# Four-layer modulated network alternating low-rank attention layers and spatial gating layers

A Trainium2 kernel in raw Bass for eight cores, and a series of changes to it. Each change is traced through the code, then its result is given.

Each layer normalises its input into the transposed array `A`, multiplies it by weights loaded into a ring of four buffers `W0` to `W3`, and finishes with a gated output projection. TensorE runs matmuls and transposes into eight PSUM banks, ScalarE and VectorE evacuate and normalise them, the Pool queue loads weights, and the `sp` queue moves most of the other data. `AR` is divided by hand into weight buffers, slabs and small rows, and parts of it are reused under several names. Ordering comes from `Tok` objects: an operation waits for the earlier accesses recorded in the tokens that it names in `r`, `w` and `wp`. `tok_split` and `tok_join` pass these records on when bytes change from one name to another.

## The kernel

This version passes the check below. Parts that the changes do not touch are left out, as marked.

~~~python
import numpy as np
from contextlib import ExitStack
import concourse.bass as bass
import concourse.mybir as mybir
from concourse.bass_utils import run_bass_kernel_spmd
F32 = mybir.dt.float32
BF16 = mybir.dt.bfloat16
AF = mybir.ActivationFunctionType
ALU = mybir.AluOpType
AX = mybir.AxisListType
S = 2048
D = 2048
DEPTH = 4
EPS = 1e-6
NEG = -30000.0
CE = ("pe", "act", "dve", "pool")
class Tok:
    __slots__ = ("name", "w", "r", "closed", "pr", "psum", "at", "hold")
    ALL = []
    def __init__(self, name, psum=False):
        self.name = name
        self.psum = psum
        self.reset()
        Tok.ALL.append(self)
    def reset(self):
        self.w = {}
        self.r = {}
        self.pr = {}
        self.closed = False
        self.at = 0
        self.hold = 0
def _merge(d, s):
    for k, v in s.items():
        if d.get(k, 0) < v:
            d[k] = v
class Prog:
    NS = 8
    def __init__(self, nc, es):
        self.nc = nc
        self.hook = None
        self.sem = {e: es.enter_context(nc.semaphore("s_" + e)) for e in CE}
        self.cnt = {e: 0 for e in CE}
        self.dq = ("sp", "pool", "act")
        self.dsem = {q: [es.enter_context(nc.semaphore("d_%s%d" % (q, i))) for i in range(self.NS)] for q in self.dq}
        self.reset()
    def reset(self):
        self.cnt = {e: 0 for e in CE}
        self.dval = {q: [0] * self.NS for q in self.dq}
        self.dnext = {q: 0 for q in self.dq}
        self.stream = {e: [] for e in ("pe", "act", "dve", "pool", "sp")}
        self.pend = {e: ([], [], []) for e in CE}
        self.pendset = {e: set() for e in CE}
        self.nops = 0
    def semh(self, key):
        if isinstance(key, tuple):
            return self.dsem[key[0]][key[1]]
        return self.sem[key]
    def _publish(self, r, w, wp, key, val):
# ... lines 59 to 67 left out
        for t in wp:
# ... lines 69 to 73 left out
            else:
                if t.w.get(key, 0) < val:
                    t.w[key] = val
    def op(self, eng, fn, r=(), w=(), wp=(), sig=True, dma=False, wl=False):
        if not wl:
            self.nops += 1
            for t in (*r, *w, *wp):
                t.at = self.nops
            for t in (*w, *wp):
                if t.hold:
# ... lines 84 to 115 left out
        if eng == "pe":
            waits.pop("pe", None)
        elif xs:
            ownv = 0
            for t in r:
# ... lines 121 to 130 left out
            else:
                waits.pop(eng, None)
        if dma:
            q = eng
# ... lines 135 to 176 left out
def build(depth=DEPTH, stop=None):
    Tok.ALL = []
    nc = bass.Bass("TRN2", target_bir_lowering=False)
    def din(name, shape, dt=F32):
        return nc.dram_tensor(name, list(shape), dt, kind="ExternalInput").ap()
    def dscr(name, shape, dt):
        return nc.dram_tensor(name, list(shape), dt).ap()
# ... lines 184 to 206 left out
    out = nc.dram_tensor("out", [S, D], F32, kind="ExternalOutput").ap()
    XS = [dscr("XA", [S, D], F32), dscr("XB", [S, D], F32)]
    MROW = dscr("MROW", [12, D], F32)
    QN = dscr("QN", [8, 128, S], BF16)
    QR = dscr("QR", [4, 128, S], BF16)
    KN = dscr("KN", [8, 128, S], BF16)
    VA = dscr("VA", [S, 1024], BF16)
    BQ = dscr("BQ", [8, 128, S], BF16)
    BK = dscr("BK", [8, 128, S], BF16)
    BV = dscr("BV", [S, 1024], BF16)
    GT = dscr("GT", [S, D], BF16)
    UG = dscr("UG", [16, 128, S], BF16)
    VR = dscr("VR", [S, D], F32)
    es = ExitStack()
    with es:
        def sb(name, shape, dt):
            return es.enter_context(nc.sbuf_tensor(name, list(shape), dt))
        A = sb("A", [128, 16 * 2048], BF16)
        A3 = A[:].rearrange("p (k t) -> p k t", t=2048)
        AR = sb("AR", [128, 142 * 512], BF16)
        WB = [AR[:, 8192 * i:8192 * (i + 1)] for i in range(4)]
        SL = [AR[:, 32768 + 4096 * i:32768 + 4096 * (i + 1)] for i in range(8)]
        HB = [AR[:, 65536 + 2048 * i:65536 + 2048 * (i + 1)] for i in range(2)]
        row = AR[0:1, 69632:70656].bitcast(F32)
        brow = AR[0:1, 70656:71680].bitcast(F32)
        grow = AR[0:1, 71680:72704].bitcast(F32)
        PS = es.enter_context(nc.psum_tensor("PS", [128, 4096], F32))
        identb = sb("identb", [128, 128], BF16)
        onesb = sb("onesb", [128, 128], BF16)
        onesf = sb("onesf", [128, 128], F32)
        csT = sb("csT", [128, 16], BF16)
        ccol_t = AR[:, 71680:71712].bitcast(F32)
        crep_t = sb("crep_t", [128, 16], F32)
        lng_t = AR[:, 69632 + 256:69632 + 288].bitcast(F32)
        lnb_t = AR[:, 69632 + 288:69632 + 320].bitcast(F32)
        st = sb("st", [128, 60], F32)
        P = Prog(nc, es)
        A_t = [[Tok("A%d_%d" % (k, t)) for t in range(16)] for k in range(16)]
        WB_t = [Tok("WB%d" % i) for i in range(4)]
        H_t = [Tok("H%d" % i) for i in range(16)]
        HB_t = [Tok("HB%d" % i) for i in range(2)]
        PS_t = [Tok("PS%d" % i, psum=True) for i in range(8)]
        c_t = Tok("consts")
        st_t = [Tok("st%d" % i) for i in range(5)]
        row_t = Tok("row")
        brow_t = Tok("brow")
        grow_t = Tok("grow")
# ... lines 254 to 266 left out
        def H(i):
            return SL[i // 2][:, (i % 2) * 2048:(i % 2) * 2048 + 2048]
        def H32(i):
            return H(i).bitcast(F32)
        def Fs(j):
            return SL[j].bitcast(F32)
        def F_t(j):
            return [H_t[2 * j], H_t[2 * j + 1]]
        def bank(b):
            return PS[:, b * 512:(b + 1) * 512]
        def Ag(k, g):
            return A_t[k][4 * g:4 * g + 4]
        def mm(o, lhsT, rhs, start, stop, r, w, sig):
            P.op("pe", lambda e: e.matmul(o, lhsT, rhs, start=start, stop=stop), r=r, w=w, sig=sig)
        def act(o, i, func, r, w=(), wp=(), bias=None, scale=None, accum=None):
            kw = {}
            if bias is not None:
                kw["bias"] = bias
            if scale is not None:
                kw["scale"] = scale
            if accum is not None:
                kw["accum_out"] = accum
            P.op("act", lambda e: e.activation(out=o, in_=i, func=func, **kw), r=r, w=w, wp=wp)
        def ts(eng, o, i, s1, s2, op0, op1, r, w=(), wp=()):
            if s2 is None:
                P.op(eng, lambda e: e.tensor_scalar(o, i, s1, None, op0), r=r, w=w, wp=wp)
            else:
                P.op(eng, lambda e: e.tensor_scalar(o, i, s1, s2, op0, op1), r=r, w=w, wp=wp)
        def stt(eng, o, i0, sc, i1, op0, op1, r, w=(), wp=()):
            P.op(eng, lambda e: e.scalar_tensor_tensor(o, i0, sc, i1, op0, op1), r=r, w=w, wp=wp)
        def tt(eng, o, i0, i1, op, r, w=(), wp=()):
            P.op(eng, lambda e: e.tensor_tensor(o, i0, i1, op), r=r, w=w, wp=wp)
        def cp(eng, o, i, r, w=(), wp=()):
            P.op(eng, lambda e: e.tensor_copy(o, i), r=r, w=w, wp=wp)
        def recip(o, i, r, w=(), wp=()):
            P.op("dve", lambda e: e.reciprocal(o, i), r=r, w=w, wp=wp)
        def mset(eng, o, val, w=(), wp=()):
            P.op(eng, lambda e: e.memset(o, val), w=w, wp=wp)
        def dma(q, o, i, r=(), w=(), wp=(), slow=False):
            if slow:
                P.op(q, lambda e: e.dma_start(out=o, in_=i, allow_slow_non_contiguous=True), r=r, w=w, wp=wp, dma=True)
            else:
                P.op(q, lambda e: e.dma_start(out=o, in_=i), r=r, w=w, wp=wp, dma=True)
        def chk(name):
            if stop == name:
                raise _Stop()
        rr = {"bank": 0, "fm": 0, "w": 0, "st": 0, "b6": 0, "mod": 0}
        def nb():
            b = rr["bank"] % 8
            rr["bank"] += 1
            return b
        def nfm():
            b = 4 * (rr["fm"] % 2)
            rr["fm"] += 1
            return b
        plan = {"bufs": [], "fns": [], "ready": [], "k": 0, "issued": 0}
        WBUF = {"W%d" % i: (WB[i], [WB_t[i]]) for i in range(4)}
        WBUF["V2"] = (AR[:, 32768:40960], [H_t[k] for k in range(0, 4)])
        WBUF["V3"] = (AR[:, 40960:49152], [H_t[k] for k in range(4, 8)])
        def wpump(force=-1):
            while plan["issued"] < len(plan["fns"]):
                j = plan["issued"]
                if j > force and P.nops < plan["ready"][j]:
                    return
                plan["issued"] += 1
                plan["fns"][j]()
        def wload_generic(buf, issue_fn):
            k = plan["k"]
            plan["k"] += 1
            if P.hook is None:
                plan["fns"].append(issue_fn)
                plan["ready"].append(max(t.at for t in WBUF[buf][1]))
                issue_fn()
            elif plan["issued"] <= k:
                wpump(k)
        def ring():
            rr["w"] += 1
            return "W%d" % ((rr["w"] - 1) % 4)
        def wload(src, nkc, ncols, bufcols=None, col_off=0, buf=None):
            bufcols = bufcols or ncols
            buf = buf or ring()
            ap, toks = WBUF[buf]
            view = ap[:, 0:nkc * bufcols].rearrange("p (k c) -> p k c", c=bufcols)
            def issue():
                P.op("pool", lambda e: e.dma_start(out=view[:, :, col_off:col_off + ncols], in_=src.rearrange("(k p) c -> p k c", p=128)),
                     w=toks, dma=True, wl=True)
            wload_generic(buf, issue)
            return view, toks
        def consts():
            dma("pool", identb[:], ident_d[:, :], w=[c_t])
            mset("dve", onesb[:], 1.0, wp=[c_t])
            mset("dve", onesf[:], 1.0, wp=[c_t])
            dma("sp", ccol_t, ccol[:, :], w=[grow_t])
            dma("sp", crep_t[:], crep[:, :], wp=[c_t])
            act(csT[:], ccol_t, AF.Silu, r=[grow_t], wp=[c_t])
        mod_seq = [(0, cg) for cg in (4, 5, 6, 7, 0, 1, 2, 3, 8, 9, 10, 11)] + [(l, cg) for l in (1, 2, 3) for cg in range(12)]
        def mod_pre(n):
            if n >= len(mod_seq):
                return
            l, cg = mod_seq[n]
            c0 = (cg % 4) * 512
            dma("sp", brow, b_mod[l:l + 1, cg * 512:(cg + 1) * 512], w=[brow_t])
            if cg // 4 == 1:
                dma("sp", grow, g_pre[l:l + 1, c0:c0 + 512], w=[grow_t])
            elif cg // 4 == 2:
                dma("sp", grow, g_post[l:l + 1, c0:c0 + 512], w=[grow_t])
        def mod_group(l, cg, b=None):
            n = rr["mod"]
            assert mod_seq[n] == (l, cg)
            rr["mod"] += 1
            if n == 0:
                mod_pre(0)
# ... lines 379 to 386 left out
            if kind == 1:
                stt("dve", row, row, 1.0, grow, ALU.add, ALU.mult, r=[row_t, grow_t], w=[row_t])
            elif kind == 2:
                tt("dve", row, row, grow, ALU.mult, r=[row_t, grow_t], w=[row_t])
            m = l * 3 + kind
            dma("sp", MROW[m:m + 1, c0:c0 + 512], row, r=[row_t], wp=[M_t[m]])
            mod_pre(n + 1)
        tail = []
        def later(toks, fn):
            for t in toks:
                t.hold += 1
            def go():
                for t in toks:
                    t.hold -= 1
                fn()
            return go
        def tick():
            keep = []
            for n, fn in tail:
                if n <= 1:
                    fn()
                else:
                    keep.append((n - 1, fn))
            tail[:] = keep
        def b6():
            rr["b6"] += 1
            return (rr["b6"] - 1) % 6
        def tail_flush():
            for n, fn in tail:
                fn()
            tail[:] = []
        def rep_load(j, m):
            dma("sp", Fs(j), MROW[m:m + 1, :].broadcast_to([128, D]), r=[M_t[m]], w=F_t(j))
        def norm_stages(l_out, l_next, Xprev, Xnext):
            AR_, BR_ = 6, 7
            cols = {}
            def xs(t_):
                return 3 + t_ % 3
            def ys(t_):
                return 1 + t_ % 2
            def load(t_):
                dma("sp", Fs(xs(t_)), Xprev[t_ * 128:(t_ + 1) * 128, :], r=[X_t[id(Xprev)][t_]], w=F_t(xs(t_)))
            def newst(t_):
                si = rr["st"] % 5
                rr["st"] += 1
                cols[t_] = (si, si * 12)
            def s1(t_):
                si, c = cols[t_]
                s_ = [st_t[si]]
                y, x = Fs(ys(t_)), Fs(xs(t_))
                P.op("dve", lambda e: e.tensor_reduce(st[:, c + 4:c + 5], st[:, c:c + 4], AX.X, ALU.add), r=s_, w=s_)
                act(st[:, c + 5:c + 6], st[:, c + 4:c + 5], AF.Sqrt, r=s_, w=s_, bias=EPS, scale=1.0 / D)
                recip(st[:, c + 6:c + 7], st[:, c + 5:c + 6], r=s_, w=s_)
                stt("dve", x, y, st[:, c + 6:c + 7], x, ALU.mult, ALU.add, r=F_t(ys(t_)) + F_t(xs(t_)) + s_, w=F_t(xs(t_)))
                dma("sp", Xnext[t_ * 128:(t_ + 1) * 128, :], x, r=F_t(xs(t_)), w=[X_t[id(Xnext)][t_]])
            def s2(t_):
                si, c = cols[t_]
                s_ = [st_t[si]]
                y, x = Fs(ys(t_)), Fs(xs(t_))
                h, ht = HB[t_ % 2], HB_t[t_ % 2]
                act(h, x, AF.Square, r=F_t(xs(t_)), w=s_ + [ht], accum=st[:, c + 7:c + 8])
                act(st[:, c + 8:c + 9], st[:, c + 7:c + 8], AF.Sqrt, r=s_, w=s_, bias=EPS, scale=1.0 / D)
                recip(st[:, c + 9:c + 10], st[:, c + 8:c + 9], r=s_, w=s_)
                stt("dve", y, x, st[:, c + 9:c + 10], Fs(AR_), ALU.mult, ALU.mult, r=F_t(xs(t_)) + F_t(AR_) + s_, w=F_t(ys(t_)))
                tt("pool", h, y, Fs(BR_), ALU.add, r=F_t(ys(t_)) + F_t(BR_), w=[ht])
                ht.hold += 1
            def s3(t_):
                h, ht = HB[t_ % 2], HB_t[t_ % 2]
                ht.hold -= 1
                for q in range(2):
                    b = 6 + q
                    tp = bank(b).bitcast(BF16)
                    for j in range(8):
                        fc = 8 * q + j
                        o, i_ = tp[:, j * 128:(j + 1) * 128], h[:, fc * 128:(fc + 1) * 128]
                        P.op("pe", lambda e, o=o, i_=i_: e.transpose(o, i_, identb[:]), r=[ht, c_t], w=[PS_t[b]], sig=(j == 7))
                    dst = A3[:, 8 * q:8 * q + 8, t_ * 128:(t_ + 1) * 128]
                    src = tp.rearrange("p (c t) -> p c t", t=128)
                    act(dst, src, AF.Copy, r=[PS_t[b]], w=[A_t[8 * q + j][t_] for j in range(8)])
            def hold2(t_):
                return F_t(xs(t_)) + F_t(ys(t_)) + F_t(AR_) + F_t(BR_)
            return load, newst, s1, s2, s3, cols, hold2
        def norm0():
            rep_load(6, 1)
            rep_load(7, 0)
            load, newst, s1, s2, s3, cols, hold2 = norm_stages(None, 0, x_in, None)
            load(0)
            load(1)
            def step(t_):
                if 2 <= t_ <= 17:
                    s3(t_ - 2)
                if t_ < 16:
                    newst(t_)
                    s2(t_)
                if t_ + 2 < 16:
                    load(t_ + 2)
            return step
        def out_norm(l, w_out_l, Xprev, Xnext, make_h, bufs):
            load, newst, s1, s2, s3, cols, hold2 = norm_stages(l, l + 1, Xprev, Xnext)
            ws = []
            for cg in range(4):
                ws.append(wload(w_out_l[:, cg * 512:(cg + 1) * 512], 16, 512, buf=bufs[cg]))
            rep_load(0, l * 3 + 2)
            load(0)
            def more():
                load(1)
                if make_h:
                    rep_load(6, l * 3 + 4)
                    rep_load(7, l * 3 + 3)
            if not tail:
                more()
                more = None
            units = [(t_, cg) for cg in range(4) for t_ in (0, 1)]
            units += [(t_, cg) for t_ in range(2, 14) for cg in range(4)]
            units += [(t_, cg) for cg in range(4) for t_ in (14, 15)]
            tasks = {}
            for u, (t_, cg) in enumerate(units):
                wv, wt = ws[cg]
                if cg == 0:
                    newst(t_)
                b = b6()
                for kc in range(16):
                    mm(bank(b), A3[:, kc, t_ * 128:(t_ + 1) * 128], wv[:, kc, :], kc == 0, kc == 15,
                       r=[A_t[kc][t_]] + wt, w=[PS_t[b]], sig=(kc == 15))
                si, c = cols[t_]
                j = 1 + t_ % 2
                tt("dve", Fs(j)[:, cg * 512:(cg + 1) * 512], bank(b), Fs(0)[:, cg * 512:(cg + 1) * 512], ALU.mult,
                   r=[PS_t[b]] + F_t(0), wp=F_t(j))
                act(bank(b), bank(b), AF.Square, r=[PS_t[b]], w=[st_t[si]] if cg == 0 else [], wp=[] if cg == 0 else [st_t[si]],
                    accum=st[:, c + cg:c + cg + 1])
                if cg == 3:
                    s1(t_)
                    if make_h:
                        tasks.setdefault(u + 1, []).append(later(hold2(t_), lambda t_=t_: s2(t_)))
                        tasks.setdefault(u + 6, []).append(lambda t_=t_: s3(t_))
                    if t_ + 2 < 16:
                        tasks.setdefault(u, []).append(lambda t_=t_: load(t_ + 2))
                tick()
                if more is not None and not tail:
                    more()
                    more = None
                for fn in tasks.pop(u, []):
                    fn()
            for u in sorted(tasks):
                for fn in tasks[u]:
                    tail.append((u - 63, fn))
        def fm_unit(wv, wt, cols, nkc, rhs_fn, b, tg, M=128):
            for kc in range(nkc):
                rhs, rt = rhs_fn(kc, tg)
                mm(bank(b)[0:M, :], wv[:, kc, cols], rhs, kc == 0, kc == nkc - 1, r=wt + rt, w=[PS_t[b]], sig=(kc == nkc - 1))
            tick()
        def fm_block(wv, wt, cols, nkc, rhs_fn, b0, M=128, banks=None):
            for kc in range(nkc):
                for tg in range(4):
                    rhs, rt = rhs_fn(kc, tg)
                    b = b0 + tg
                    mm(bank(b)[0:M, :], wv[:, kc, cols], rhs, kc == 0, kc == nkc - 1, r=wt + rt, w=[PS_t[b]], sig=(kc == nkc - 1))
        def rhs_A(kc, tg):
            return A3[:, kc, tg * 512:(tg + 1) * 512], Ag(kc, tg)
        def tm_tile(t_, rhs_fn, nkc, lhs_fn):
            b = nb()
            for kc in range(nkc):
                lhsT, lt = lhs_fn(kc, t_)
                rhs, rt = rhs_fn(kc)
                mm(bank(b), lhsT, rhs, kc == 0, kc == nkc - 1, r=lt + rt, w=[PS_t[b]], sig=(kc == nkc - 1))
            return b
        def lhs_A(kc, t_):
            return A3[:, kc, t_ * 128:(t_ + 1) * 128], [A_t[kc][t_]]
        ev = {"i": 0}
        def evac_copy(o, i_, r, w=(), wp=()):
            ev["i"] += 1
            if ev["i"] % 2 == 0:
                act(o, i_, AF.Copy, r=r, w=w, wp=wp)
            else:
                cp("dve", o, i_, r=r, w=w, wp=wp)
        LRN_t = [Tok("LR%d" % k) for k in range(9)]
        RT_t = [Tok("RT%d" % i) for i in range(4)]
        def rope_tm(src, srct, ngr, t_, ta, tb, dst, rtok, wtok):
            cs_ = H32(0)[:, t_ * 64:t_ * 64 + 64]
            c_b = cs_[:, 0:32].unsqueeze(1).to_broadcast([128, 2 * ngr, 32])
            s_b = cs_[:, 32:64].unsqueeze(1).to_broadcast([128, 2 * ngr, 32])
            v3 = src.rearrange("p (g c) -> p g c", c=32)
            tt("dve", ta.rearrange("p (g c) -> p g c", c=32), v3, c_b, ALU.mult, r=srct + [H_t[0]], w=[rtok])
            tt("dve", tb.rearrange("p (g c) -> p g c", c=32), v3, s_b, ALU.mult, r=srct + [H_t[0]], wp=[rtok])
            ta4, tb4_, d4 = [z.rearrange("p (g h c) -> p g h c", h=2, c=32) for z in (ta, tb, dst)]
            tt("dve", d4[:, :, 0, :], ta4[:, :, 0, :], tb4_[:, :, 1, :], ALU.subtract, r=[rtok], w=[wtok])
            tt("dve", d4[:, :, 1, :], ta4[:, :, 1, :], tb4_[:, :, 0, :], ALU.add, r=[rtok], wp=[wtok])
        def even_layer(i, mods, pre):
            w_in = ab_w_in[i]
            tok_split(H_t[1], LRN_t[0:3])
            dma("sp", H32(0), ropecs[:, :], w=[H_t[0]])
            gq_r, gkv_r = H32(1)[:, 0:512], H32(1)[:, 512:768]
            ta_s, tb_s = H32(1)[:, 768:832], H32(1)[:, 832:896]
            dma("sp", gq_r, a_g_q[i:i + 1, :].broadcast_to([128, 512]), w=[LRN_t[0]])
            dma("sp", gkv_r, a_g_kv[i:i + 1, :].broadcast_to([128, 256]), wp=[LRN_t[0]])
            tok_split(row_t, LRN_t[3:6])
            wv, wt = wload(w_in[:, 0:512], 16, 512)
            bb_ = WBUF["W%d" % (rr["w"] % 4)]
            tok_split(bb_[1][0], LRN_t[6:9])
            wv1, wt1 = wload(w_in[:, 512:832], 16, 320)
            sets = []
            for q, rw in enumerate((AR[:, 69632:70656], bb_[0][:, 5120:6144])):
                sets.append((rw[:, 0:512], rw[:, 512:768], rw[:, 768:960], LRN_t[3 + 3 * q:6 + 3 * q]))
                mset("dve", rw[:, 768:960], 0.0, w=[sets[q][3][2]])
            bc_, bd_ = ring(), ring()
            cq_ap, cq_tk = WBUF[bc_]
            ck_ap, ck_tk = WBUF[bd_]
            cqn = [cq_ap[:, 2048 * k:2048 * k + 2048] for k in range(4)]
            ckvn = [ck_ap[:, 2048 * k:2048 * k + 2048] for k in range(2)]
            KRz = [(H(10), H_t[10]), (HB[1], HB_t[1])]
            def lr_stats(t_, bc, bk):
                cq_s, ckv_s, KT, T3 = sets[t_ % 2]
                sc = H32(1)[:, 896 + 8 * (t_ % 2):904 + 8 * (t_ % 2)]
                tk = [LRN_t[1 + t_ % 2]]
                act(cq_s, bank(bc), AF.Square, r=[PS_t[bc]], w=[T3[0]] + tk, scale=512.0 ** -0.5, accum=sc[:, 0:1])
                act(ckv_s, bank(bk)[:, 0:256], AF.Square, r=[PS_t[bk]], w=[T3[1]], wp=tk, scale=256.0 ** -0.5, accum=sc[:, 1:2])
                act(sc[:, 2:4], sc[:, 0:2], AF.Sqrt, r=tk, w=tk, bias=EPS, scale=1.0)
                recip(sc[:, 4:6], sc[:, 2:4], r=tk, w=tk)
                stt("dve", cq_s, bank(bc), sc[:, 4:5], gq_r, ALU.mult, ALU.mult, r=[PS_t[bc], LRN_t[0]] + tk, w=[T3[0]])
                stt("dve", ckv_s, bank(bk)[:, 0:256], sc[:, 5:6], gkv_r, ALU.mult, ALU.mult, r=[PS_t[bk], LRN_t[0]] + tk, w=[T3[1]])
                rope_tm(bank(bk)[:, 256:320], [PS_t[bk]], 1, t_, ta_s, tb_s, KT[:, 64:128], RT_t[0], T3[2])
            def lr_trans(t_):
                cq_s, ckv_s, KT, T3 = sets[t_ % 2]
                b = 6 + t_ % 2
                tp = bank(b).bitcast(BF16)
                srcs = [(cq_s[:, 128 * k:128 * k + 128], T3[0]) for k in range(4)]
                srcs += [(ckv_s[:, 128 * k:128 * k + 128], T3[1]) for k in range(2)]
                srcs += [(KT[:, 64:192], T3[2]), (KT[:, 0:128], T3[2])]
                for j, (i_, tk) in enumerate(srcs):
                    o = tp[:, j * 128:(j + 1) * 128]
                    P.op("pe", lambda e, o=o, i_=i_: e.transpose(o, i_, identb[:]), r=[tk, c_t], w=[PS_t[b]], sig=(j == 7))
                ts_ = slice(t_ * 128, (t_ + 1) * 128)
                act(cq_ap.rearrange("p (k t) -> p k t", t=2048)[:, :, ts_], tp[:, 0:512].rearrange("p (k t) -> p k t", t=128), AF.Copy,
                    r=[PS_t[b]], wp=cq_tk)
                act(ck_ap.rearrange("p (k t) -> p k t", t=2048)[:, :, ts_], tp[:, 512:1024].rearrange("p (k t) -> p k t", t=128), AF.Copy,
                    r=[PS_t[b]], wp=ck_tk)
            if pre is not None:
                pre(0)
                pre(1)
                pre(2)
            for t_ in range(16):
                if pre is not None:
                    pre(t_ + 3)
                bc = b6()
                for kc in range(16):
                    mm(bank(bc), A3[:, kc, t_ * 128:(t_ + 1) * 128], wv[:, kc, :], kc == 0, kc == 15,
                       r=[A_t[kc][t_]] + wt, w=[PS_t[bc]], sig=(kc == 15))
                tick()
                if t_ > 0:
                    lr_trans(t_ - 1)
                bk = b6()
                for kc in range(16):
                    mm(bank(bk)[:, 0:320], A3[:, kc, t_ * 128:(t_ + 1) * 128], wv1[:, kc, :], kc == 0, kc == 15,
                       r=[A_t[kc][t_]] + wt1, w=[PS_t[bk]], sig=(kc == 15))
                tick()
                lr_stats(t_, bc, bk)
            lr_trans(15)
            chk("g1")
            tok_join(H_t[1], LRN_t[0:3])
            tok_join(row_t, LRN_t[3:6])
            tok_join(bb_[1][0], [bb_[1][0]] + LRN_t[6:9])
            bb_[1][0].at = P.nops + 1
            for k in range(2):
                dma("sp", KRz[k][0], ck_ap[:, 4096 + 2048 * k:6144 + 2048 * k], r=ck_tk, w=[KRz[k][1]])
            wkv, wkt = wload(a_w_ukv[i], 2, 2048)
            wkv4 = wkv.rearrange("p k (h c) -> p k h c", c=256)
            bq_ = ring()
            wq4 = WBUF[bq_][0][:, 0:6144].rearrange("p (k h c) -> p k h c", k=4, c=192)
            wqt = WBUF[bq_][1]
            def wq_issue():
                P.op("pool", lambda e: e.dma_start(out=WBUF[bq_][0][:, 0:6144].rearrange("p (k c) -> p k c", c=1536), in_=a_w_uq[i].rearrange("(k p) c -> p k c", p=128)),
                     w=wqt, dma=True, wl=True)
            wload_generic(bq_, wq_issue)
            def rhs_ckv(kc, tg):
                return ckvn[kc][:, tg * 512:(tg + 1) * 512], ck_tk
            eh = [12, 13, 14, 15]
            ek = 0
            for h in range(8):
                b0 = nfm()
# ... lines 666 to 671 left out
            for t_ in range(16):
                hi = eh[ek % 4]
                ek += 1
                for half in range(2):
                    b = tm_tile(t_, lambda kc: (wkv4[:, kc, 4 * half:4 * half + 4, 128:256], wkt), 2,
                                lambda kc, t2: (ckvn[kc][:, t2 * 128:(t2 + 1) * 128], ck_tk))
                    evac_copy(H(hi)[:, half * 512:half * 512 + 512], bank(b), r=[PS_t[b]], wp=[H_t[hi]])
                dma("sp", VA[t_ * 128:(t_ + 1) * 128, :], H(hi)[:, 0:1024], r=[H_t[hi]], wp=[VA_t])
            chk("kv")
            tok_split(H_t[3], RT_t[2:4])
            qr_p = []
            def qr_trans():
                t_ = qr_p.pop(0)
                QT = H(3)[:, 512 * (t_ % 2):512 * (t_ % 2) + 512]
                b = nb()
                tp = bank(b).bitcast(BF16)
                for j in range(4):
                    o, i_ = tp[:, j * 128:(j + 1) * 128], QT[:, j * 128:(j + 1) * 128]
                    P.op("pe", lambda e, o=o, i_=i_: e.transpose(o, i_, identb[:]), r=[RT_t[2 + t_ % 2], c_t], w=[PS_t[b]], sig=(j == 3))
                hs = 4 + (t_ // 4) % 2
                sv = H(hs).rearrange("p (j t) -> p j t", t=512)
                act(sv[:, :, (t_ % 4) * 128:(t_ % 4) * 128 + 128], tp[:, 0:512].rearrange("p (j t) -> p j t", t=128), AF.Copy,
                    r=[PS_t[b]], wp=[H_t[hs]])
                if t_ % 4 == 3:
                    tg = t_ // 4
                    dma("sp", QR[:, :, tg * 512:(tg + 1) * 512].rearrange("j p t -> p j t"), sv, r=[H_t[hs]], wp=QR_t)
            def qr_unit(t_):
                b = nb()
                for kc in range(4):
                    mm(bank(b), cqn[kc][:, t_ * 128:(t_ + 1) * 128], wq4[:, kc, :, 128:192], kc == 0, kc == 3,
                       r=wqt + cq_tk, w=[PS_t[b]], sig=(kc == 3))
                rope_tm(bank(b), [PS_t[b]], 8, t_, H32(2)[:, 0:512], H32(2)[:, 512:1024], H(3)[:, 512 * (t_ % 2):512 * (t_ % 2) + 512],
                        H_t[2], RT_t[2 + t_ % 2])
                qr_p.append(t_)
            for h in range(8):
                hi = eh[ek % 4]
                ek += 1
                for tg in range(4):
                    b = nb()
                    for kc in range(4):
                        mm(bank(b), wq4[:, kc, h, 0:128], cqn[kc][:, tg * 512:(tg + 1) * 512], kc == 0, kc == 3,
                           r=wqt + cq_tk, w=[PS_t[b]], sig=(kc == 3))
                    act(H(hi)[:, tg * 512:(tg + 1) * 512], bank(b), AF.Copy, r=[PS_t[b]], wp=[H_t[hi]])
                    if tg % 2 == 0:
                        qr_unit(2 * h + tg // 2)
                    elif len(qr_p) > 1:
                        qr_trans()
                dma("sp", QN[h], H(hi), r=[H_t[hi]], w=[QN_t[h]])
            qr_trans()
            tok_join(H_t[3], RT_t[2:4])
            chk("q")
            early, at_run = attn(i, KRz)
            def stage(k, n):
                return H(12 + k // 4)[:, 512 * (k % 4):512 * (k % 4) + 512 * n], PTA_t[k:k + n]
            def slab(c0):
                if len(mods) > 12:
                    mods.pop(0)()
                return wload(w_in[:, c0:c0 + 512], 16, 512)
            def fm_cols(c0, dst, dst_t):
                for blk in range(8):
                    if blk % 4 == 0:
                        wv_, wt_ = slab(c0 + blk * 128)
                    b0 = nfm()
                    fm_block(wv_, wt_, slice((blk % 4) * 128, (blk % 4) * 128 + 128), 16, rhs_A, b0)
                    o, ot = stage(4 * (blk % 2), 4)
                    for tg in range(4):
                        evac_copy(o[:, tg * 512:(tg + 1) * 512], bank(b0 + tg), r=[PS_t[b0 + tg]], w=[ot[tg]])
                    dma("sp", dst[blk], o, r=ot, w=[dst_t[blk]])
            def tm_cols(c0, fn, dst, dst_t):
                wv_, wt_ = slab(c0)
                for t_ in range(16):
                    b = tm_tile(t_, lambda kc: (wv_[:, kc, :], wt_), 16, lhs_A)
                    o, ot = stage(t_ % 8, 1)
                    fn(o, bank(b), r=[PS_t[b]], w=ot)
                    dma("sp", dst[t_ * 128:(t_ + 1) * 128, :], o, r=ot, wp=[dst_t])
# ... lines 747 to 752 left out
            for cg in (0, 2, 1, 3):
                tm_cols(3904 + cg * 512, lambda o, i_, r, w: act(o, i_, AF.Silu, r=r, w=w), GT[:, cg * 512:(cg + 1) * 512], GT_t[cg])
                if cg == 2:
                    early(2)
            while len(mods) > 12:
                mods.pop(0)()
            chk("inproj")
            at_run(mods)
        bt_t = [Tok("bt%d" % i) for i in range(2)]
        def tok_split(parent, children):
            assert not parent.hold
            for ch in children:
                ch.w = dict(parent.w)
                ch.r = dict(parent.r)
                ch.pr = dict(parent.pr)
                ch.closed = parent.closed
        def tok_join(parent, children):
            w, r, pr = {}, {}, {}
            for ch in children:
                _merge(w, ch.w)
                _merge(r, ch.r)
                _merge(r, ch.w)
                _merge(pr, ch.pr)
            parent.w, parent.r, parent.pr, parent.closed = w, r, pr, True
# ... lines 777 to 781 left out
        def a_items(n):
            out_ = []
            for G in range(8):
                tiles = [(kt, 0, 256) for kt in range(2 * G)] + [(2 * G, 0, 256), (2 * G + 1, 128, 128)]
                its = []
                for k in range(0, len(tiles), 2):
                    its.append([(kt, c0, N, 256 * j) for j, (kt, c0, N) in enumerate(tiles[k:k + 2])])
                for k, tl in enumerate(its):
                    masks = [(64, off) for kt, c0, N, off in tl if kt >= 2 * G]
                    out_.append(("a", n, G, k == 0, k == len(its) - 1, tl, masks, False))
            return out_
        def b_items(n):
            out_ = []
            for G in range(8):
                its = [([(2 * G, 0, 256, 0), (2 * G + 1, 128, 128, 256)] + ([(2 * G - 1, 0, 128, 384)] if G > 0 else []), [], True)]
                if G == 1:
                    its.append(([(1, 128, 128, 0), (0, 0, 256, 128)], [], False))
                elif G > 1:
                    its.append(([(2 * G - 1, 128, 128, 0), (2 * G - 2, 0, 256, 128), (2 * G - 4, 0, 128, 384)],
                                [(0, 448)], False))
                    its.append(([(2 * G - 3, 0, 256, 0)],
                                [(0, 192)], False))
                for k, (tl, masks, bias) in enumerate(its):
                    out_.append(("b", n, G, k == 0, k == len(its) - 1, tl, masks, bias))
            return out_
        def attn(i, KRz):
            VS = 130
            KB_, VB_ = 2048, 16 * VS
# ... lines 810 to 822 left out
            for k in range(3):
                ch.append((SS_t[k], base_ss + 512 * k, base_ss + 512 * k + 512))
            def tok_map(srcs, dsts):
                for d, lo, hi in dsts:
                    tok_join(d, [t for t, a_, b_ in srcs if a_ < hi and b_ > lo])
            tok_map(hr, ch)
            R0 = AR[:, 32768:]
            tok_split(H_t[9], SS_t[3:7])
            tok_split(H_t[11], SS_t[7:11])
            tok_split(HB_t[0], SS_t[11:15])
            tok_split(H_t[12], PTA_t[0:4])
            tok_split(H_t[13], PTA_t[4:8])
            tok_split(H_t[14], TP_t + PTB_t[0:2])
            tok_split(H_t[15], bt_t + PTB_t[2:4])
            slots = [R0[:, base_ss + 512 * k:base_ss + 512 * k + 512] for k in range(3)]
            slots += [H(9)[:, k * 512:(k + 1) * 512] for k in range(4)] + [H(11)[:, k * 512:(k + 1) * 512] for k in range(4)]
            slots += [HB[0][:, k * 512:(k + 1) * 512] for k in range(4)]
            PTA = [H(12 + k // 4)[:, 512 * (k % 4):512 * (k % 4) + 512] for k in range(8)]
            PTB = [H(14 + k // 2)[:, 1024 + 512 * (k % 2):1536 + 512 * (k % 2)] for k in range(4)]
            TP = [H(14)[:, k * 256:(k + 1) * 256] for k in range(4)]
            bt = [H32(15)[:, k * 256:(k + 1) * 256] for k in range(2)]
            scl = {"a": 192.0 ** -0.5, "b": 128.0 ** -0.5}
            def kv(kind, n):
                k = 2 * (n % 2) + (kind == "b")
                lo, mid, hi = kvr[k]
                return R0[:, lo:mid], KV_t[2 * k], R0[:, mid:hi].rearrange("p (t d) -> p t d", d=VS), KV_t[2 * k + 1]
            for kind in "ab":
                for n in range(2):
                    k_, kt_, v_, vt_ = kv(kind, n)
                    mset("dve", v_[:, :, 128:129], 1.0, w=[vt_])
            def load_kv(kind, n):
                if n > 7:
                    return
                k_, kt_, v_, vt_ = kv(kind, n)
                kd, kdt, vd, vdt = (KN, KN_t, VA, VA_t) if kind == "a" else (BK, BK_t, BV, BV_t)
                dma("sp", k_, kd[n], r=[kdt[n]], w=[kt_])
                dma("sp", v_[:, :, 0:128], vd[:, n * 128:(n + 1) * 128].rearrange("(t p) d -> p t d", p=128), r=[vdt], w=[vt_])
                if kind == "b":
                    dma("sp", bt[n % 2], tb4[i, n], w=[bt_t[n % 2]])
            def set_of(kind, n, g):
                k = (4 * n + g) % 3
                return [3 * k, 3 * k + 1, 3 * k + 2] if kind == "a" else [9 + 2 * k, None, 10 + 2 * k]
# ... lines 865 to 893 left out
            def run(mods):
# ... lines 895 to 912 left out
                def take():
                    b = min([k for k in range(8) if k not in osince], key=lambda k: (blast[k], k))
                    bclk[0] += 1
                    blast[b] = bclk[0]
                    return b
                def take_o():
                    b = take()
                    osince[b] = True
                    return b
                def free_o(b):
                    bclk[0] += 1
                    blast[b] = bclk[0]
                    del osince[b]
# ... lines 926 to 988 left out
                def evict(x, kind, n, G, ob):
# ... lines 990 to 996 left out
                    O = bank(ob)[:, 0:258].rearrange("p (b c) -> p b c", c=129)
# ... lines 998 to 1003 left out
                    def trans():
                        tb_ = take_o()
                        tp = bank(tb_).bitcast(BF16)
                        for q in range(2):
                            o, i_ = tp[:, q * 128:(q + 1) * 128], TP[ti][:, q * 128:(q + 1) * 128]
                            P.op("pe", lambda e, o=o, i_=i_: e.transpose(o, i_, identb[:]), r=[TP_t[ti], c_t], w=[PS_t[tb_]], sig=(q == 1))
                        cp("dve", A3[:, chunk, G * 256:(G + 1) * 256], tp[:, 0:256], r=[PS_t[tb_]], w=[A_t[chunk][2 * G], A_t[chunk][2 * G + 1]])
                        free_o(tb_)
# ... lines 1012 to 1016 left out
                LA = 5
# ... lines 1018 to 1039 left out
        def odd_layer(i):
# ... lines 1041 to 1043 left out
            def Wn(j):
                return "W%d" % ((base + j) % 4)
            E = Fs(4)
# ... lines 1047 to 1051 left out
            def sgb(k):
                return H(14 + k // 4)[:, (k % 4) * 512:(k % 4) * 512 + 512]
            def prep_load():
                P.op("pool", lambda e: e.dma_start(out=wsb, in_=sg_w_s[i].rearrange("g i j -> i g j")), w=[H_t[10]], dma=True)
                dma("sp", bsrow, sg_b_s[i:i + 1, :], w=[H_t[12]])
                tok_split(row_t, BN_t + [LN_t])
                dma("sp", lng_t, lng_col[:, i * 16:(i + 1) * 16], w=[LN_t])
                dma("sp", lnb_t, lnb_col[:, i * 16:(i + 1) * 16], wp=[LN_t])
# ... lines 1060 to 1115 left out
                            def prod(tg=tg, k_=k_, ub=ub, ug=ug, ugt=ugt):
                                tt("dve", ug[:, tg * 512:(tg + 1) * 512], bank(ub[tg]), sgb(k_), ALU.mult, r=[PS_t[ub[tg]], SG_t[k_]], wp=[ugt])
# ... lines 1118 to 1130 left out
            def load_ug(n):
                p = n % 2
                dma("sp", H(12 + p).rearrange("p (c t) -> p c t", t=128), UG[:, :, n * 128:(n + 1) * 128].rearrange("c p t -> p c t"),
                    r=UG_t, w=[H_t[12 + p]])
# ... lines 1135 to 1246 left out
            def _(e):
                P.emit("pe", e)
            @block.scalar
            def _(e):
                P.emit("act", e)
            @block.vector
            def _(e):
                P.emit("dve", e)
            @block.gpsimd
            def _(e):
                P.emit("pool", e)
            @block.sync
            def _(e):
                P.emit("sp", e)
        build.stats = {e: len(s) for e, s in P.stream.items()}
    return nc
def _host_inputs(inputs, b):
# ... lines 1264 to 1266 left out
    def col(v):
        return np.ascontiguousarray(np.asarray(v, dtype=f).reshape(-1, 128).T)
    def cols(m):
        return np.ascontiguousarray(np.concatenate([col(m[l]) for l in range(m.shape[0])], axis=1))
# ... lines 1271 to 1274 left out
    TB = tab[:, :, idx]
# ... lines 1276 to 1299 left out
_NC = {}
# ... lines 1301 to 1318 left out
~~~

## The check

Each version is built for the chip and then run in the instruction-level simulator with its race detector on. The run must end, and the outputs must be finite and agree with the reference within bounds. A version can fail by a data race (a PSUM bank conflict among them), a semaphore race, a deadlock, NaN or inf, wrong values, a read of memory that it has not written, or a refusal by the build. The simulator fills memory that was never written with NaN and refuses most reads of bytes that still belong to an earlier tile.

## Change 1, to the kernel above

~~~diff
--- before.py
+++ after.py
@@ -473,13 +473,13 @@
             load(0)
             load(1)
             def step(t_):
-                if 2 <= t_ <= 17:
-                    s3(t_ - 2)
                 if t_ < 16:
                     newst(t_)
                     s2(t_)
                 if t_ + 2 < 16:
                     load(t_ + 2)
+                if 1 <= t_ <= 16:
+                    s3(t_ - 1)
             return step
         def out_norm(l, w_out_l, Xprev, Xnext, make_h, bufs):
             load, newst, s1, s2, s3, cols, hold2 = norm_stages(l, l + 1, Xprev, Xnext)
@@ -559,7 +559,7 @@
                 act(o, i_, AF.Copy, r=r, w=w, wp=wp)
             else:
                 cp("dve", o, i_, r=r, w=w, wp=wp)
-        LRN_t = [Tok("LR%d" % k) for k in range(9)]
+        LRN_t = [Tok("LR%d" % k) for k in range(6)]
         RT_t = [Tok("RT%d" % i) for i in range(4)]
         def rope_tm(src, srct, ngr, t_, ta, tb, dst, rtok, wtok):
             cs_ = H32(0)[:, t_ * 64:t_ * 64 + 64]
@@ -580,38 +580,35 @@
             dma("sp", gq_r, a_g_q[i:i + 1, :].broadcast_to([128, 512]), w=[LRN_t[0]])
             dma("sp", gkv_r, a_g_kv[i:i + 1, :].broadcast_to([128, 256]), wp=[LRN_t[0]])
             tok_split(row_t, LRN_t[3:6])
+            rw = AR[:, 69632:70656]
+            cq_s, ckv_s, KT = rw[:, 0:512], rw[:, 512:768], rw[:, 768:960]
+            mset("dve", KT, 0.0, w=[LRN_t[5]])
             wv, wt = wload(w_in[:, 0:512], 16, 512)
-            bb_ = WBUF["W%d" % (rr["w"] % 4)]
-            tok_split(bb_[1][0], LRN_t[6:9])
             wv1, wt1 = wload(w_in[:, 512:832], 16, 320)
-            sets = []
-            for q, rw in enumerate((AR[:, 69632:70656], bb_[0][:, 5120:6144])):
-                sets.append((rw[:, 0:512], rw[:, 512:768], rw[:, 768:960], LRN_t[3 + 3 * q:6 + 3 * q]))
-                mset("dve", rw[:, 768:960], 0.0, w=[sets[q][3][2]])
             bc_, bd_ = ring(), ring()
             cq_ap, cq_tk = WBUF[bc_]
             ck_ap, ck_tk = WBUF[bd_]
             cqn = [cq_ap[:, 2048 * k:2048 * k + 2048] for k in range(4)]
             ckvn = [ck_ap[:, 2048 * k:2048 * k + 2048] for k in range(2)]
             KRz = [(H(10), H_t[10]), (HB[1], HB_t[1])]
+            lr = {"n": 0}
             def lr_stats(t_, bc, bk):
-                cq_s, ckv_s, KT, T3 = sets[t_ % 2]
+                lr["n"] += 1
                 sc = H32(1)[:, 896 + 8 * (t_ % 2):904 + 8 * (t_ % 2)]
                 tk = [LRN_t[1 + t_ % 2]]
-                act(cq_s, bank(bc), AF.Square, r=[PS_t[bc]], w=[T3[0]] + tk, scale=512.0 ** -0.5, accum=sc[:, 0:1])
-                act(ckv_s, bank(bk)[:, 0:256], AF.Square, r=[PS_t[bk]], w=[T3[1]], wp=tk, scale=256.0 ** -0.5, accum=sc[:, 1:2])
+                act(cq_s, bank(bc), AF.Square, r=[PS_t[bc]], w=[LRN_t[3]] + tk, scale=512.0 ** -0.5, accum=sc[:, 0:1])
+                act(ckv_s, bank(bk)[:, 0:256], AF.Square, r=[PS_t[bk]], w=[LRN_t[4]], wp=tk, scale=256.0 ** -0.5, accum=sc[:, 1:2])
                 act(sc[:, 2:4], sc[:, 0:2], AF.Sqrt, r=tk, w=tk, bias=EPS, scale=1.0)
                 recip(sc[:, 4:6], sc[:, 2:4], r=tk, w=tk)
-                stt("dve", cq_s, bank(bc), sc[:, 4:5], gq_r, ALU.mult, ALU.mult, r=[PS_t[bc], LRN_t[0]] + tk, w=[T3[0]])
-                stt("dve", ckv_s, bank(bk)[:, 0:256], sc[:, 5:6], gkv_r, ALU.mult, ALU.mult, r=[PS_t[bk], LRN_t[0]] + tk, w=[T3[1]])
-                rope_tm(bank(bk)[:, 256:320], [PS_t[bk]], 1, t_, ta_s, tb_s, KT[:, 64:128], RT_t[0], T3[2])
+                stt("dve", cq_s, bank(bc), sc[:, 4:5], gq_r, ALU.mult, ALU.mult, r=[PS_t[bc], LRN_t[0]] + tk, w=[LRN_t[3]])
+                stt("dve", ckv_s, bank(bk)[:, 0:256], sc[:, 5:6], gkv_r, ALU.mult, ALU.mult, r=[PS_t[bk], LRN_t[0]] + tk, w=[LRN_t[4]])
+                rope_tm(bank(bk)[:, 256:320], [PS_t[bk]], 1, t_, ta_s, tb_s, KT[:, 64:128], RT_t[0], LRN_t[5])
             def lr_trans(t_):
-                cq_s, ckv_s, KT, T3 = sets[t_ % 2]
                 b = 6 + t_ % 2
                 tp = bank(b).bitcast(BF16)
-                srcs = [(cq_s[:, 128 * k:128 * k + 128], T3[0]) for k in range(4)]
-                srcs += [(ckv_s[:, 128 * k:128 * k + 128], T3[1]) for k in range(2)]
-                srcs += [(KT[:, 64:192], T3[2]), (KT[:, 0:128], T3[2])]
+                srcs = [(cq_s[:, 128 * k:128 * k + 128], LRN_t[3]) for k in range(4)]
+                srcs += [(ckv_s[:, 128 * k:128 * k + 128], LRN_t[4]) for k in range(2)]
+                srcs += [(KT[:, 64:192], LRN_t[5]), (KT[:, 0:128], LRN_t[5])]
                 for j, (i_, tk) in enumerate(srcs):
                     o = tp[:, j * 128:(j + 1) * 128]
                     P.op("pe", lambda e, o=o, i_=i_: e.transpose(o, i_, identb[:]), r=[tk, c_t], w=[PS_t[b]], sig=(j == 7))
@@ -623,10 +620,9 @@
             if pre is not None:
                 pre(0)
                 pre(1)
-                pre(2)
             for t_ in range(16):
                 if pre is not None:
-                    pre(t_ + 3)
+                    pre(t_ + 2)
                 bc = b6()
                 for kc in range(16):
                     mm(bank(bc), A3[:, kc, t_ * 128:(t_ + 1) * 128], wv[:, kc, :], kc == 0, kc == 15,
@@ -640,14 +636,14 @@
                        r=[A_t[kc][t_]] + wt1, w=[PS_t[bk]], sig=(kc == 15))
                 tick()
                 lr_stats(t_, bc, bk)
+            chk("g1")
+            if len(mods) > 12:
+                mods.pop(0)()
             lr_trans(15)
-            chk("g1")
+            for k in range(2):
+                dma("sp", KRz[k][0], ck_ap[:, 4096 + 2048 * k:6144 + 2048 * k], r=ck_tk, w=[KRz[k][1]])
             tok_join(H_t[1], LRN_t[0:3])
             tok_join(row_t, LRN_t[3:6])
-            tok_join(bb_[1][0], [bb_[1][0]] + LRN_t[6:9])
-            bb_[1][0].at = P.nops + 1
-            for k in range(2):
-                dma("sp", KRz[k][0], ck_ap[:, 4096 + 2048 * k:6144 + 2048 * k], r=ck_tk, w=[KRz[k][1]])
             wkv, wkt = wload(a_w_ukv[i], 2, 2048)
             wkv4 = wkv.rearrange("p k (h c) -> p k h c", c=256)
             bq_ = ring()
@@ -714,10 +710,9 @@
                     act(H(hi)[:, tg * 512:(tg + 1) * 512], bank(b), AF.Copy, r=[PS_t[b]], wp=[H_t[hi]])
                     if tg % 2 == 0:
                         qr_unit(2 * h + tg // 2)
-                    elif len(qr_p) > 1:
+                    elif qr_p:
                         qr_trans()
                 dma("sp", QN[h], H(hi), r=[H_t[hi]], w=[QN_t[h]])
-            qr_trans()
             tok_join(H_t[3], RT_t[2:4])
             chk("q")
             early, at_run = attn(i, KRz)
~~~

The change gives `lr_stats` and `lr_trans` one scratch set in `row`'s bytes, shortens the `norm0` and `qr_trans` lags, and runs a pending `mods` entry before `lr_trans(15)`. Two things are to be checked: whether the scratch that `lr_trans(15)` reads still holds tile 15's values after that entry, and whether `bq_ = ring()` takes a buffer other than those holding `cqn` and `ckvn`.

`row` is `AR[0:1, 69632:70656].bitcast(F32)`, 512 fp32 values on partition 0. `rw` is `AR[:, 69632:70656]`, so `cq_s`, `ckv_s` and `KT` now share those bytes for every tile. `tok_split(row_t, LRN_t[3:6])` copied the records once. After it, `lr_stats` and `lr_trans` record their accesses to these bytes in `LRN_t[3:6]` only, while the printed lines of `mod_group` handle `row` under `row_t`, as in `tt("dve", row, row, grow, ALU.mult, r=[row_t, grow_t], w=[row_t])`. `tok_join(row_t, LRN_t[3:6])` still lies below both.

The entry's VectorE writes of `row` come after `lr_stats(15)`. For these bytes the eight transposes of `lr_trans(15)` wait only for the writers recorded in `LRN_t[3:6]`. Neither side waits for the other, so TensorE can read columns 0 to 959 of `rw` while VectorE replaces partition 0.

From the first `w_in` slab, six printed `ring()` calls over four buffers give `bq_` the second slab's buffer; a call inside the entry would move it to `bc_`. That line comes later; the unordered write of `row` is already a race.

Verdict: it fails with a data race.

Result: the version failed with a data race.

~~~text
RaceCondition: Single-core race (core 0)
WRITE(AR) without proper synchronization with prior op READ(AR) which is PE instruction #1033, but this WRITE is only synchronized with PE instructions through #1032.
Prior Instruction I-1189 :  PE Matmult out=[dt.bfloat16@PS_set+7168:[[8192, 128], [1, 128]]] in=[dt.bfloat16@identb_set:[[128, 128], [1, 128]], dt.bfloat16@AR_set+69632:[[72704, 128], [1, 128]]] start_tensor_calc=True stop_tensor_calc=True is_transpose=True tile_size=(128, 128) tile_position=(0, 0) 
Current Instruction I-36744 : DVE TensorTensor out=[dt.float32@AR_set+34816:[[36352, 1], [1, 512]]] in=[dt.float32@PS_set:[[4096, 1], [1, 512]], dt.float32@AR_set+35328:[[36352, 1], [1, 512]]] op=AluOpType.add  update:S[s_dve]++1
~~~

## Change 2, to the kernel above

~~~diff
--- before.py
+++ after.py
@@ -640,14 +640,14 @@
                        r=[A_t[kc][t_]] + wt1, w=[PS_t[bk]], sig=(kc == 15))
                 tick()
                 lr_stats(t_, bc, bk)
+            chk("g1")
+            if len(mods) > 12:
+                mods.pop(0)()
             lr_trans(15)
-            chk("g1")
+            for k in range(2):
+                dma("sp", KRz[k][0], ck_ap[:, 4096 + 2048 * k:6144 + 2048 * k], r=ck_tk, w=[KRz[k][1]])
             tok_join(H_t[1], LRN_t[0:3])
             tok_join(row_t, LRN_t[3:6])
-            tok_join(bb_[1][0], [bb_[1][0]] + LRN_t[6:9])
-            bb_[1][0].at = P.nops + 1
-            for k in range(2):
-                dma("sp", KRz[k][0], ck_ap[:, 4096 + 2048 * k:6144 + 2048 * k], r=ck_tk, w=[KRz[k][1]])
             wkv, wkt = wload(a_w_ukv[i], 2, 2048)
             wkv4 = wkv.rearrange("p k (h c) -> p k h c", c=256)
             bq_ = ring()
~~~

The change runs a pending `mods` entry before `lr_trans(15)`, moves the `KRz` copies ahead of the joins, and removes the `tok_join` and `.at` update for `bb_`. Two things are to be checked: whether that entry leaves the live `row` scratch, `cqn` and `ckvn` intact, and whether any later load into `bb_`'s buffer waits for the transposes that read the `LRN_t[6:9]` scratch.

`lr_trans(15)` uses `sets[t_ % 2]`, that is `sets[1]` in `bb_`'s columns from 5120; `row`'s bytes are `sets[0]`, last filled for tile 14. `lr_trans(14)` precedes tile 15's `bk` matmuls, and VectorE's products in `lr_stats(15)` wait for those. Matmuls complete in program order and VectorE's queue is strictly first in, first out (the Trainium skill, "TensorE: Matmul & The Clock Gate"), so a later VectorE write of `row` finds set 0 read. No printed line of `mod_group` writes `cqn` or `ckvn`, but one `ring()` call inside the entry would move `bq_` to `bc_`, whose buffer holds `cqn`.

The guard `if len(mods) > 12:` skips the entry in a layer with twelve or fewer. There the six `ring()` calls from the first slab to `bq_` give it the second slab's buffer, `bb_`. `wq_issue` writes columns 0 to 6143 under `w=wqt`. That token records the `bk` matmuls through `wt1`; the scratch accesses of `lr_stats(15)` and `lr_trans(15)` sit in `LRN_t[6:9]`, which nothing joins. The load waits for the last `bk` matmul, while ScalarE's square into column 5120 onward comes after that matmul in the code. Load and scratch accesses are unordered: a race.

Verdict: it fails with a data race.

Result: the version failed with a data race.

~~~text
RaceCondition: Single-core race (core 0)
WRITE(AR) without proper synchronization with prior op WRITE(AR) which is Activation instruction #1301, but this WRITE is only synchronized with Activation instructions through #1298. The current op is SDMA packets on SWDGE queue 0 (qPoolDynamic) engines 0,1,2,3,4,5,6,7,8,9,10,11,12,13,14,15 (#75 on engine 0).
Prior Instruction I-33584 : ACT Activation out=[dt.bfloat16@AR_set+29696:[[72704, 128], [1, 512]], dt.float32@AR_set+18312:[[36352, 128], [1, 1]]] in=[dt.float32@PS_set+2048:[[4096, 128], [1, 512]], 0, 0.04419417382415922, 0] func=ActivationFunctionType.Square  update:S[s_act]++1
[cut]
~~~

## Change 3, to the kernel above

~~~diff
--- before.py
+++ after.py
@@ -559,7 +559,7 @@
                 act(o, i_, AF.Copy, r=r, w=w, wp=wp)
             else:
                 cp("dve", o, i_, r=r, w=w, wp=wp)
-        LRN_t = [Tok("LR%d" % k) for k in range(9)]
+        LRN_t = [Tok("LR%d" % k) for k in range(6)]
         RT_t = [Tok("RT%d" % i) for i in range(4)]
         def rope_tm(src, srct, ngr, t_, ta, tb, dst, rtok, wtok):
             cs_ = H32(0)[:, t_ * 64:t_ * 64 + 64]
@@ -580,38 +580,35 @@
             dma("sp", gq_r, a_g_q[i:i + 1, :].broadcast_to([128, 512]), w=[LRN_t[0]])
             dma("sp", gkv_r, a_g_kv[i:i + 1, :].broadcast_to([128, 256]), wp=[LRN_t[0]])
             tok_split(row_t, LRN_t[3:6])
+            rw = AR[:, 69632:70656]
+            cq_s, ckv_s, KT = rw[:, 0:512], rw[:, 512:768], rw[:, 768:960]
+            mset("dve", KT, 0.0, w=[LRN_t[5]])
             wv, wt = wload(w_in[:, 0:512], 16, 512)
-            bb_ = WBUF["W%d" % (rr["w"] % 4)]
-            tok_split(bb_[1][0], LRN_t[6:9])
             wv1, wt1 = wload(w_in[:, 512:832], 16, 320)
-            sets = []
-            for q, rw in enumerate((AR[:, 69632:70656], bb_[0][:, 5120:6144])):
-                sets.append((rw[:, 0:512], rw[:, 512:768], rw[:, 768:960], LRN_t[3 + 3 * q:6 + 3 * q]))
-                mset("dve", rw[:, 768:960], 0.0, w=[sets[q][3][2]])
             bc_, bd_ = ring(), ring()
             cq_ap, cq_tk = WBUF[bc_]
             ck_ap, ck_tk = WBUF[bd_]
             cqn = [cq_ap[:, 2048 * k:2048 * k + 2048] for k in range(4)]
             ckvn = [ck_ap[:, 2048 * k:2048 * k + 2048] for k in range(2)]
             KRz = [(H(10), H_t[10]), (HB[1], HB_t[1])]
+            lr = {"n": 0}
             def lr_stats(t_, bc, bk):
-                cq_s, ckv_s, KT, T3 = sets[t_ % 2]
+                lr["n"] += 1
                 sc = H32(1)[:, 896 + 8 * (t_ % 2):904 + 8 * (t_ % 2)]
                 tk = [LRN_t[1 + t_ % 2]]
-                act(cq_s, bank(bc), AF.Square, r=[PS_t[bc]], w=[T3[0]] + tk, scale=512.0 ** -0.5, accum=sc[:, 0:1])
-                act(ckv_s, bank(bk)[:, 0:256], AF.Square, r=[PS_t[bk]], w=[T3[1]], wp=tk, scale=256.0 ** -0.5, accum=sc[:, 1:2])
+                act(cq_s, bank(bc), AF.Square, r=[PS_t[bc]], w=[LRN_t[3]] + tk, scale=512.0 ** -0.5, accum=sc[:, 0:1])
+                act(ckv_s, bank(bk)[:, 0:256], AF.Square, r=[PS_t[bk]], w=[LRN_t[4]], wp=tk, scale=256.0 ** -0.5, accum=sc[:, 1:2])
                 act(sc[:, 2:4], sc[:, 0:2], AF.Sqrt, r=tk, w=tk, bias=EPS, scale=1.0)
                 recip(sc[:, 4:6], sc[:, 2:4], r=tk, w=tk)
-                stt("dve", cq_s, bank(bc), sc[:, 4:5], gq_r, ALU.mult, ALU.mult, r=[PS_t[bc], LRN_t[0]] + tk, w=[T3[0]])
-                stt("dve", ckv_s, bank(bk)[:, 0:256], sc[:, 5:6], gkv_r, ALU.mult, ALU.mult, r=[PS_t[bk], LRN_t[0]] + tk, w=[T3[1]])
-                rope_tm(bank(bk)[:, 256:320], [PS_t[bk]], 1, t_, ta_s, tb_s, KT[:, 64:128], RT_t[0], T3[2])
+                stt("dve", cq_s, bank(bc), sc[:, 4:5], gq_r, ALU.mult, ALU.mult, r=[PS_t[bc], LRN_t[0]] + tk, w=[LRN_t[3]])
+                stt("dve", ckv_s, bank(bk)[:, 0:256], sc[:, 5:6], gkv_r, ALU.mult, ALU.mult, r=[PS_t[bk], LRN_t[0]] + tk, w=[LRN_t[4]])
+                rope_tm(bank(bk)[:, 256:320], [PS_t[bk]], 1, t_, ta_s, tb_s, KT[:, 64:128], RT_t[0], LRN_t[5])
             def lr_trans(t_):
-                cq_s, ckv_s, KT, T3 = sets[t_ % 2]
                 b = 6 + t_ % 2
                 tp = bank(b).bitcast(BF16)
-                srcs = [(cq_s[:, 128 * k:128 * k + 128], T3[0]) for k in range(4)]
-                srcs += [(ckv_s[:, 128 * k:128 * k + 128], T3[1]) for k in range(2)]
-                srcs += [(KT[:, 64:192], T3[2]), (KT[:, 0:128], T3[2])]
+                srcs = [(cq_s[:, 128 * k:128 * k + 128], LRN_t[3]) for k in range(4)]
+                srcs += [(ckv_s[:, 128 * k:128 * k + 128], LRN_t[4]) for k in range(2)]
+                srcs += [(KT[:, 64:192], LRN_t[5]), (KT[:, 0:128], LRN_t[5])]
                 for j, (i_, tk) in enumerate(srcs):
                     o = tp[:, j * 128:(j + 1) * 128]
                     P.op("pe", lambda e, o=o, i_=i_: e.transpose(o, i_, identb[:]), r=[tk, c_t], w=[PS_t[b]], sig=(j == 7))
@@ -642,12 +639,10 @@
                 lr_stats(t_, bc, bk)
             lr_trans(15)
             chk("g1")
+            for k in range(2):
+                dma("sp", KRz[k][0], ck_ap[:, 4096 + 2048 * k:6144 + 2048 * k], r=ck_tk, w=[KRz[k][1]])
             tok_join(H_t[1], LRN_t[0:3])
             tok_join(row_t, LRN_t[3:6])
-            tok_join(bb_[1][0], [bb_[1][0]] + LRN_t[6:9])
-            bb_[1][0].at = P.nops + 1
-            for k in range(2):
-                dma("sp", KRz[k][0], ck_ap[:, 4096 + 2048 * k:6144 + 2048 * k], r=ck_tk, w=[KRz[k][1]])
             wkv, wkt = wload(a_w_ukv[i], 2, 2048)
             wkv4 = wkv.rearrange("p k (h c) -> p k h c", c=256)
             bq_ = ring()
@@ -714,10 +709,9 @@
                     act(H(hi)[:, tg * 512:(tg + 1) * 512], bank(b), AF.Copy, r=[PS_t[b]], wp=[H_t[hi]])
                     if tg % 2 == 0:
                         qr_unit(2 * h + tg // 2)
-                    elif len(qr_p) > 1:
+                    elif qr_p:
                         qr_trans()
                 dma("sp", QN[h], H(hi), r=[H_t[hi]], w=[QN_t[h]])
-            qr_trans()
             tok_join(H_t[3], RT_t[2:4])
             chk("q")
             early, at_run = attn(i, KRz)
~~~

The change replaces the two alternating low-rank scratch sets with one in `row`'s bytes, drops the `bb_` split and join, and runs `qr_trans` one step after each `qr_unit`. Two things are to be checked: whether `LRN_t[3:6]` keeps each `lr_stats` write behind the previous tile's `lr_trans` reads, and whether `qr_p` is empty, with all sixteen tiles transposed, before `tok_join(H_t[3], RT_t[2:4])`.

Iteration `t_` issues the `bc` matmuls, `lr_trans(t_ - 1)`, the `bk` matmuls, then `lr_stats(t_, bc, bk)`. The eight transposes read under `LRN_t[3]` (four), `LRN_t[4]` (two) and `LRN_t[5]` (two), and the signal sits on `j == 7`. `lr_stats` writes the same bytes under `w=[LRN_t[3]]`, `w=[LRN_t[4]]` and, through `rope_tm`, `LRN_t[5]`, so each write waits for the previous tile's reads. `KT` is cleared once over 192 columns and the rope fills only columns 64 to 127, so its zeros stay. `bb_`'s buffer now holds `wv1` alone, 16 × 320 columns read under `wt1`, and the `wq_issue` load waits on that token.

The head loop calls `qr_unit` at `tg` 0 and 2: 8 × 2 = 16 tiles, numbered `2 * h + tg // 2`. At `tg` 1 and 3 `qr_p` holds exactly one entry and `qr_trans` pops it. The sixteenth pop is at `h` 7, `tg` 3, after which the list is empty and four `QR` stores have been issued. `tok_join(H_t[3], RT_t[2:4])` then collects every read.

Verdict: it passes the check.

Result: the version passed the check.

## Change 4, on top of change 3

~~~diff
--- before.py
+++ after.py
@@ -473,13 +473,13 @@
             load(0)
             load(1)
             def step(t_):
-                if 2 <= t_ <= 17:
-                    s3(t_ - 2)
                 if t_ < 16:
                     newst(t_)
                     s2(t_)
                 if t_ + 2 < 16:
                     load(t_ + 2)
+                if 1 <= t_ <= 16:
+                    s3(t_ - 1)
             return step
         def out_norm(l, w_out_l, Xprev, Xnext, make_h, bufs):
             load, newst, s1, s2, s3, cols, hold2 = norm_stages(l, l + 1, Xprev, Xnext)
@@ -620,10 +620,9 @@
             if pre is not None:
                 pre(0)
                 pre(1)
-                pre(2)
             for t_ in range(16):
                 if pre is not None:
-                    pre(t_ + 3)
+                    pre(t_ + 2)
                 bc = b6()
                 for kc in range(16):
                     mm(bank(bc), A3[:, kc, t_ * 128:(t_ + 1) * 128], wv[:, kc, :], kc == 0, kc == 15,
~~~

The change moves `s3` to the end of `norm0`'s `step`, one tile behind `s2` instead of two, and calls `pre` two tiles ahead instead of three. Two things are to be checked: whether `s3(t_ - 2)` has read `HB[t_ % 2]` and released its hold before `s2(t_)` rewrites it, and whether every tile's columns of `A3` are written before the matmuls that read them.

`s2(t_)` writes `HB[t_ % 2]` and ends with `ht.hold += 1`; `s3` starts with `ht.hold -= 1` and then transposes that buffer under `r=[ht, c_t]`. The new `step(t_ - 1)` ends in `s3(t_ - 2)`, and `step(t_)` begins with `newst(t_)` and `s2(t_)`. Tiles `t_ - 2` and `t_` share a buffer, so the hold is back at 0 and sixteen transposes are recorded in `ht` before `s2(t_)` names `w=s_ + [ht]`. Between `s2(t_ - 2)` and `s3(t_ - 2)` the one other write of an `HB` buffer is that of `s2(t_ - 1)`, to the other buffer. Each token therefore carries at most one hold.

Tile `t_`'s columns of `A3` are written by `s3(t_)`, in `step(t_ + 1)`. Before iteration `t_`'s matmuls the calls have reached `pre(t_ + 2)`, so `s3(t_ + 1)` is already issued where there is such a tile. Iteration 0 has `pre(0)`, `pre(1)` and `pre(2)` behind it; iteration 15 has `pre(16)`, which runs `s3(15)`, and `pre(17)`, which does nothing. The matmuls name `A_t[kc][t_]`, the tokens that the copies in `s3` write, so each waits for its own tile.

Verdict: it passes the check.

Result: the version passed the check.

## Change 5, to the kernel above

~~~diff
--- before.py
+++ after.py
@@ -642,12 +642,10 @@
                 lr_stats(t_, bc, bk)
             lr_trans(15)
             chk("g1")
+            for k in range(2):
+                dma("sp", KRz[k][0], ck_ap[:, 4096 + 2048 * k:6144 + 2048 * k], r=ck_tk, w=[KRz[k][1]])
             tok_join(H_t[1], LRN_t[0:3])
             tok_join(row_t, LRN_t[3:6])
-            tok_join(bb_[1][0], [bb_[1][0]] + LRN_t[6:9])
-            bb_[1][0].at = P.nops + 1
-            for k in range(2):
-                dma("sp", KRz[k][0], ck_ap[:, 4096 + 2048 * k:6144 + 2048 * k], r=ck_tk, w=[KRz[k][1]])
             wkv, wkt = wload(a_w_ukv[i], 2, 2048)
             wkv4 = wkv.rearrange("p k (h c) -> p k h c", c=256)
             bq_ = ring()
~~~

The change removes the `tok_join` of `LRN_t[6:9]` into `bb_`'s token and its `.at` update, and moves the `KRz` copies ahead of the remaining joins. Two things are to be checked: whether the `wq_issue` load into `bb_`'s buffer waits for the transposes that read the scratch at columns 5120 to 6143, and whether `wpump` cannot issue that load before the scratch's last use.

`tok_split(bb_[1][0], LRN_t[6:9])` hands `bb_`'s records to the children once. `lr_stats(15)` then writes `sets[1]`, in `bb_`'s columns from 5120, and `lr_trans(15)` reads it, recorded in the children alone. `bb_`'s own token sees the `bk` matmuls through `wt1`, the last of them just before `lr_stats(15)`.

Six `ring()` calls, from the first `w_in` slab to `bq_`, over four buffers give `bq_` the second slab's buffer, which is `bb_`. `wq_issue` writes columns 0 to 6143 under `w=wqt`. With the join gone it waits for the last `bk` matmul, but not for ScalarE's square of tile 15, VectorE's products or the transposes, which all stand after that matmul. The `KRz` copies wait on `ck_tk` on the `sp` queue and do not hold back this load.

`plan["ready"].append(max(t.at for t in WBUF[buf][1]))` now takes the count of that last `bk` matmul, so `wpump`'s test passes from there on, ahead of the scratch's last use. Load and scratch writes meet in the same bytes unordered: a race.

Verdict: it fails with a data race.

Result: the version failed with a data race.

~~~text
RaceCondition: Single-core race (core 0)
WRITE(AR) without proper synchronization with prior op WRITE(AR) which is Activation instruction #141, but this WRITE is only synchronized with Activation instructions through #138. The current op is SDMA packets on SWDGE queue 0 (qPoolDynamic) engines 0,1,2,3,4,5,6,7,8,9,10,11,12,13,14,15 (#12 on engine 0).
Prior Instruction I-30554 : ACT Activation out=[dt.bfloat16@AR_set+13312:[[72704, 128], [1, 512]], dt.float32@AR_set+18312:[[36352, 128], [1, 1]]] in=[dt.float32@PS_set:[[4096, 128], [1, 512]], 0, 0.04419417382415922, 0] func=ActivationFunctionType.Square  update:S[s_act]++1
[cut]
~~~

## Change 6, on top of change 4

~~~diff
--- before.py
+++ after.py
@@ -620,9 +620,10 @@
             if pre is not None:
                 pre(0)
                 pre(1)
+                pre(2)
             for t_ in range(16):
                 if pre is not None:
-                    pre(t_ + 2)
+                    pre(t_ + 3)
                 bc = b6()
                 for kc in range(16):
                     mm(bank(bc), A3[:, kc, t_ * 128:(t_ + 1) * 128], wv[:, kc, :], kc == 0, kc == 15,
@@ -636,8 +637,10 @@
                        r=[A_t[kc][t_]] + wt1, w=[PS_t[bk]], sig=(kc == 15))
                 tick()
                 lr_stats(t_, bc, bk)
+            chk("g1")
+            if len(mods) > 12:
+                mods.pop(0)()
             lr_trans(15)
-            chk("g1")
             for k in range(2):
                 dma("sp", KRz[k][0], ck_ap[:, 4096 + 2048 * k:6144 + 2048 * k], r=ck_tk, w=[KRz[k][1]])
             tok_join(H_t[1], LRN_t[0:3])
~~~

The change restores the three-tile lead of `pre` under the reordered `step`, and runs `chk("g1")` and a pending `mods` entry before `lr_trans(15)`. Two things are to be checked: whether `bq_ = ring()` then takes a buffer other than those holding `cqn` and `ckvn`, and whether the `row` bytes that `lr_trans(15)` reads still hold what `lr_stats(15)` wrote.

From the first `w_in` slab the printed `ring()` calls are two slabs, `bc_`, `bd_`, the `a_w_ukv` load and `bq_`. With four buffers the sixth is the second slab's, apart from `cqn` and `ckvn`; a call inside the entry would move it to `bc_`. That line lies behind the second place, which decides first. The three-tile lead is sound: `pre(17)` and `pre(18)` fall outside every branch of `step`.

In the version it starts from, `rw = AR[:, 69632:70656]` is the scratch of every tile, and `row` is partition 0 of those columns. `lr_stats(15)` writes it under `LRN_t[3:6]`; `mod_group` writes `row` on VectorE under `w=[row_t]`. The split copied `row_t`'s records once, and `tok_join(row_t, LRN_t[3:6])` stands below `lr_trans(15)`.

Once `lr_stats(15)` is done on VectorE, no token for these bytes holds back the entry's write of `row` or TensorE's transposes, whose `r=[tk, c_t]` names `LRN_t[3:6]` and `c_t` but not `row_t`. No wait joins them, and partition 0 can change while it is read: a race.

Verdict: it fails with a data race.

Result: the version failed with a data race.

~~~text
RaceCondition: Single-core race (core 0)
WRITE(AR) without proper synchronization with prior op READ(AR) which is PE instruction #1033, but this WRITE is only synchronized with PE instructions through #1032.
Prior Instruction I-1191 :  PE Matmult out=[dt.bfloat16@PS_set+7168:[[8192, 128], [1, 128]]] in=[dt.bfloat16@identb_set:[[128, 128], [1, 128]], dt.bfloat16@AR_set+69632:[[72704, 128], [1, 128]]] start_tensor_calc=True stop_tensor_calc=True is_transpose=True tile_size=(128, 128) tile_position=(0, 0) 
Current Instruction I-36746 : DVE TensorTensor out=[dt.float32@AR_set+34816:[[36352, 1], [1, 512]]] in=[dt.float32@PS_set:[[4096, 1], [1, 512]], dt.float32@AR_set+35328:[[36352, 1], [1, 512]]] op=AluOpType.add  update:S[s_dve]++1
~~~
